# A change to a kernel

A Trainium2 kernel in raw Bass. Each change is traced through the code before it is run; then its result is given, and at the end why.

## The inputs

From the reference program:

~~~python
D_MODEL = 1024
BATCH = 1
SEQ = 256
DEPTH = 2
NORM_EPS = 1e-6
GLA_HEADS = 4
GLA_DV = D_MODEL // 8
GLA_DK = GLA_DV // 2
GLA_LOWRANK = 16
GLA_TAU = 16.0
GLA_CHUNK = 64
NSA_HEADS = 8
NSA_KV_GROUPS = 2
NSA_HEAD_DIM = D_MODEL // 16
CMP_BLOCK = 32
CMP_STRIDE = 16
CMP_HIDDEN = 4 * NSA_HEAD_DIM
SEL_BLOCK = 64
N_SELECT = 8
WINDOW = 512
Q_BLOCK = 128
D_INNER = 2 * D_MODEL
SSM_HEAD_DIM = 64
SSM_HEADS = D_INNER // SSM_HEAD_DIM
SSM_GROUPS = 4
SSM_STATE = 128
CONV_K = 4
SSM_CHUNK = 64
CONV_CH = D_INNER + 2 * SSM_GROUPS * SSM_STATE
FFN_DENSE = ((8 * D_MODEL // 3 + 127) // 128) * 128
N_EXPERTS = 8
TOP_K = 2
FFN_EXPERT = 7 * D_MODEL // 2
N_EVEN = (DEPTH + 1) // 2
N_ODD = DEPTH // 2
HYB_SPLITS = (GLA_HEADS * GLA_DK, GLA_HEADS * GLA_DK, GLA_HEADS * GLA_DV, GLA_LOWRANK, GLA_HEADS * GLA_DV,
              NSA_HEADS * NSA_HEAD_DIM, 6 * NSA_KV_GROUPS * NSA_HEAD_DIM, 3 * NSA_HEADS)
HYB_IN = sum(HYB_SPLITS)
SSM_SPLITS = (D_INNER, CONV_CH, SSM_HEADS)
def setup_inputs(seed=0):
    out = dict(first_inputs(seed))
    for name, value in second_inputs(seed + 1).items():
        if name != "x":
            out[name + "_2"] = value
    return out
def setup_inputs(seed=0):
    import zlib
    import numpy as np
    out = dict(_drawn_inputs(seed))
    spreads = {}
    factors = {'gla_gk_bias': 5.297,
     'nsa_cmp_pe': 4.675,
     'ssm_conv_b': 4.262,
     'ssm_d': 2.986,
     'pre_norm_gain_2': 2.835,
     'post_norm_gain_2': 3.711,
     'b_ada_2': 2.973}
    for name, (base, spread) in spreads.items():
        noise = np.random.default_rng([zlib.crc32(name.encode()), seed]).standard_normal(out[name].shape)
        drawn = base * np.exp(spread * noise) if base else spread * noise
        out[name] = __import__('jax').numpy.asarray(drawn.astype(out[name].dtype))
    for name, factor in factors.items():
        out[name] = (out[name] * factor).astype(out[name].dtype)
    return out
~~~

## The kernel

This version passes the check below. Parts that the changes do not touch are left out, as marked.

~~~python
import math
from collections import namedtuple
from contextlib import ExitStack, nullcontext
import numpy as np
import concourse.bass as bass
from concourse import mybir
F32 = mybir.dt.float32
F32R = mybir.dt.float32r
I32 = mybir.dt.int32
U32 = mybir.dt.uint32
ALU = mybir.AluOpType
ACT = mybir.ActivationFunctionType
AX = mybir.AxisListType
D = 1024
T = 256
NT = 2
KD = 8
EPS = 1e-6
NEG = -1e30
SLOT = 4096
RING = 6
HALF = 2048
QUARTER = 1024
# ... lines 24 to 28 left out
NI = EXPERT_TILES // 2
# ... lines 30 to 39 left out
    at, out = 0, {}
    for name, width in widths:
# ... lines 42 to 48 left out
    at, out = 0, {}
    for name, width in widths:
# ... lines 51 to 60 left out
    def tick(self, sem, name, by=1):
        n = self.reached.get(sem.name, 0) + by
        self.reached[sem.name] = n
        self.brought[name] = (sem, n)
        return sem, by
    def when(self, name):
        return (None, 1) if self.known is None else self.known[name]
# ... lines 68 to 77 left out
class Banks:
# ... lines 79 to 97 left out
        held, self.turn = self.turn[-n:], self.turn[:-n]
        return held
# ... lines 100 to 106 stand in the diff
    "row_spread", "row_copied", "mix_turned", "mix_rounded", "mix_split", "added",
    "proj_out_a", "proj_out_v", "proj_turned",
# ... lines 109 to 117 left out
    "over_landed0", "over_landed1", "over_turned", "over_tensor", "over_vector", "over_scalar",
# ... lines 119 to 122 left out
    def __init__(self, arena, at=0):
        self.arena, self.at = arena, at
# ... lines 125 to 137 left out
        self.S = Semaphores(*(ctx.enter_context(nc.semaphore(n)) for n in SEMAPHORES))
        self.ledger = Ledger()
        self.tick, self.when = self.ledger.tick, self.ledger.when
        CL, CW = const_layout()
        PL, PW = param_layout()
        def sb(name, shape, dt=F32):
            return ctx.enter_context(nc.sbuf_tensor(name, shape, dt))
        self.cst = sb("cst", [128, CW])
        self.par = sb("par", [128, PW])
        self.small = sb("small", [128, 800])
        self.X = sb("X", [128, NT, D])
# ... lines 149 to 156 left out
        self.macc = sb("macc", [128, 3 * D])
        self.mods = sb("mods", [128, 6, 24])
        self.st = sb("st", [128, 64])
# ... lines 160 to 166 left out
        self.C = {n: self.cst[:, a:a + w] for n, (a, w) in CL.items()}
# ... lines 168 to 179 left out
        self.E = MoeSpace(self)
        self.N = SecondSpace(self)
        self.norm_space = NormSpace(self.arena)
        A = Space(self.arena, self.norm_space.end + 2048)
        self.final_space = [A.get(D), A.get(4, 512)]
        self.stream = Stream(self)
# ... lines 186 to 193 left out
        self.squares = 0
# ... lines 195 to 197 left out
        self.xn = A.get(NT, D)
# ... lines 199 to 239 left out
        A.at = mark
# ... lines 241 to 258 left out
        self.sp, self.sp2 = A.get(NT, 32), A.get(NT, 32)
# ... lines 260 to 276 left out
        self.xn = A.get(NT, D)
        self.hx = k.arena[:, A.at:A.at + KD * T].rearrange("p (k n) -> p k n", k=KD)
        A.at = NormSpace(k.arena).end
# ... lines 280 to 284 left out
        after = A.at
# ... lines 286 to 293 left out
        A.at = after
        self.own = [A.get(HALF) for _ in range(2)]
# ... lines 296 to 313 left out
class Stream:
    def __init__(self, k):
        d = k.d
        self.halves, self.first, self.chunks, self.chunk_of = [], {}, [], {}
        self.back = []
        for i in range(6):
# ... lines 320 to 322 left out
            self.back += steps[0:3] + before + steps[3:] + late + [("sum", i, 0)] + [g for g in gates if g not in late]
        self.back += [("rest", 5, 0), ("rest", 5, 1), ("gates", 5, 0)]
        self.at = {}
# ... lines 326 to 334 stand in the diff
            if u + 1 < len(us):
                for j in range(us[u + 1][0] // 2, us[u + 1][0] // 2 + us[u + 1][1] // 2):
                    self.add_slots("dense_gu", d["dense_gu"], j, 1)
# ... lines 338 to 344 stand in the diff
        for q in range(N_EXP * NI + 2):
            if q < N_EXP * NI:
                self.add_slots("moe_gu", d["moe_gu"], q, 1)
# ... lines 348 to 367 stand in the diff
            self.chunks.append((src, width, freed))
def landed(k, key):
    c = k.stream.chunk_of[key]
    return k.landed[c % RING], 16 * (c // RING + 1), k.ring[c % RING]
# ... lines 372 to 382 stand in the diff
        if c == k.stream.chunk_of["half", k.stream.first["second0"]] + SPLITS + RING:
            over_sync(sp, k)
        if c >= RING:
            sp.wait_ge(*k.when(k.stream.chunks[c - RING][2]))
        sp.dma_start(k.ring[c % RING][:, 0:width], src).then_inc(k.landed[c % RING], 16)
    for t in range(NT):
        for c in range(2):
            sp.wait_ge(*k.when(f"s1.added{2 * t + c}"))
            sp.dma_start(k.out[t * 128:(t + 1) * 128, c * 512:(c + 1) * 512], k.X[:, t, c * 512:(c + 1) * 512]).then_inc(S.out_landed, 16)
    sp.wait_ge(S.out_landed, 64)
def split_scalar(a, k, upto):
    while k.at_half["scalar"] <= min(upto, len(k.stream.halves) - 1):
# ... lines 395 to 401 left out
        a.activation(k.high[m % SPLITS][:, 0:w], raw[:, 0:w], ACT.Copy).then_inc(k.S.half_rounded, 1)
def split_vector(v, k, upto):
    while k.at_half["vector"] <= min(upto, len(k.stream.halves) - 1):
        m = k.at_half["vector"]
        k.at_half["vector"] += 1
        src, w = k.stream.halves[m]
# ... lines 408 to 419 left out
def mm(pe, out, a, b, start=True, stop=True):
    return pe.matmul(out, a, b, start=start, stop=stop, skip_group_check=True)
# ... lines 422 to 429 left out
BACK_PAUSE = ("gate", 4, 2 * KD)
def back_vector(v, k):
# ... lines 432 to 436 left out
        return
# ... lines 438 to 444 stand in the diff
        m = k.macc[:, part * D:(part + 1) * D]
        v.wait_ge(sem, value)
        if n == 0:
            v.wait_ge(*when("c.silu" if i == 0 else f"mod{i - 1}.sum" if kind == "step" else f"mod{i - 1}.gates"))
            v.tensor_scalar(m, w[:, :], c, None, ALU.mult).then_inc(*tick(S.mod_stepped, f"mod{i}.step{r}"))
        else:
            v.wait_ge(*when(f"mod{i}.step{before}"))
            v.scalar_tensor_tensor(out=m, in0=w[:, :], scalar=c, in1=m, op0=ALU.mult, op1=ALU.add).then_inc(*tick(S.mod_stepped, f"mod{i}.step{r}"))
    elif kind == "sum":
        bank = k.banks[k.bank_of.get(f"mod{i}.sum", 0)]
        m = k.mods[:, i, 8:16]
        v.wait_ge(*when(f"mod{i}.sum"))
        v.tensor_tensor(k.mods[:, i, 0:16], bank[:, 0:16], bias[:, 0:16], ALU.add).then_inc(*tick(S.mod_ready, f"mod{i}.summed"))
        v.wait_ge(*when(f"mod{i}.summed"))
        v.scalar_tensor_tensor(out=m, in0=m, scalar=1.0, in1=k.V[f"n{i}"], op0=ALU.add, op1=ALU.mult).then_inc(*tick(S.mod_ready, f"mod{i}.ready"))
    else:
        bank = k.banks[k.bank_of.get(f"mod{i}.gates", 0)]
        m = k.mods[:, i, 16:24]
        v.wait_ge(*when(f"mod{i}.gates"))
        v.tensor_tensor(m, bank[:, 16:24], bias[:, 16:24], ALU.add).then_inc(*tick(S.mod_ready, f"mod{i}.{'gated' if i < 4 else 'biased'}"))
        if i >= 4:
            v.wait_ge(*when(f"mod{i}.biased"))
            v.tensor_tensor(m, m, k.V[f"post{i - 4}"], ALU.mult).then_inc(*tick(S.mod_ready, f"mod{i}.gated"))
def back_tensor(pe, k):
# ... lines 469 to 472 left out
    if kind in ("step", "gate", "rest"):
        return
    lo, hi, steps = (0, 16, f"mod{i}.step15") if kind == "sum" else (16, 24, f"mod{i}.step23")
# ... lines 476 to 488 stand in the diff
        step(e, k)
def newton_vector(v, k, name, y, v2, t0):
    S, tick, when = k.S, k.tick, k.when
    v.wait_ge(*when(f"{name}.root"))
    v.reciprocal(y, t0).then_inc(*tick(S.vector_step, f"{name}.b"))
    v.wait_ge(*when(f"{name}.b"))
    v.tensor_tensor(t0, y, v2, ALU.mult).then_inc(*tick(S.vector_step, f"{name}.c"))
    v.wait_ge(*when(f"{name}.c"))
    v.tensor_tensor(t0, t0, y, ALU.mult).then_inc(*tick(S.vector_step, f"{name}.d"))
    v.wait_ge(*when(f"{name}.d"))
    v.tensor_scalar(t0, t0, -0.5, 1.5, ALU.mult, ALU.add).then_inc(*tick(S.vector_step, f"{name}.e"))
    v.wait_ge(*when(f"{name}.e"))
    v.tensor_tensor(y, y, t0, ALU.mult).then_inc(*tick(S.vector_step, f"{name}.y"))
    v.wait_ge(*when(f"{name}.y"))
def root_scalar(a, k, name, t0, v2):
    a.wait_ge(*k.when(f"{name}.mean"))
    a.activation(t0, v2, ACT.Sqrt).then_inc(*k.tick(k.S.norm_rooted, f"{name}.root"))
def fill(pe, k, banks, n):
    bank = banks.borrow(pe, "fill")
# ... lines 508 to 510 left out
def norm_tensor(pe, k, i, banks):
# ... lines 512 to 522 left out
    if i == 0:
        pe.wait_ge(*k.when("mod0.step10"))
        fill(pe, k, k.banks_turn, 5)
        back_until(pe, k, "tensor", 0, "sum")
# ... lines 527 to 533 stand in the diff
        rows = slice(t * 128, (t + 1) * 128)
        bank = k.banks[k.bank_of.get(f"n{i}.{t}.0", 0)]
        a.wait_ge(*when(f"n{i}.turn{t}.0"))
        for j in range(4):
            a.activation(fulls[2 * t][:, j, :], bank[:, j * 128:(j + 1) * 128], ACT.Identity, bias=k.mods[:, i, j:j + 1],
                         scale=k.mods[:, i, 8 + j:9 + j]).then_inc(*tick(S.norm_filled_a, f"n{i}.full{t}.0"))
# ... lines 540 to 553 stand in the diff
        v.wait_ge(*when(f"n{i}.{t}.a"))
# ... lines 555 to 562 stand in the diff
        bank = k.banks[k.bank_of.get(f"n{i}.{t}.1", 0)]
        v.wait_ge(*when(f"n{i}.turn{t}.1"))
# ... lines 565 to 572 left out
def square(a, k, name, t, c, into):
    a.activation(into, k.X[:, t, c * 512:(c + 1) * 512], ACT.Square,
                 accum_out=k.st[:, 56 + 2 * t + c:57 + 2 * t + c]).then_inc(*k.tick(k.S.squared, f"{name}.squared{2 * t + c}"))
# ... lines 576 to 579 left out
        bank = k.banks_turn.take(pe, f"{name}.{c}", f"{name}.copied{c}")
# ... lines 581 to 586 left out
        bank = k.banks[k.bank_of.get(f"{name}.{c}", 0)]
# ... lines 588 to 593 left out
        bank = banks.take(pe, f"{name}.gate.{c}", f"{name}.gate.copied{c}")
# ... lines 595 to 656 left out
def hybrid_tensor(pe, k):
    S, when = k.S, k.when
# ... lines 659 to 665 left out
    for name, width in HYB_ITEMS:
        m = k.stream.at["hyb", name]
        outs = {}
        for q in range(4):
            w = [x.rearrange("p (k n) -> p k n", k=2) for x in half(pe, k, m + q)]
            for n in range(4 if name in FEATURES else 2):
# ... lines 672 to 674 left out
                for kk in range(2):
# ... lines 676 to 679 left out
                    else:
                        last = mm3(pe, outs[n][:, 0:width], [x[:, c, n * 128:(n + 1) * 128] for x in (k.hH, k.hL)], [x[:, kk, :] for x in w],
                                   c == 0, c == 7)
            last.then_inc(S.half_used, 1)
# ... lines 684 to 692 stand in the diff
    while live:
        advance(live)
        back_steps(pe, k, "tensor", 2, ("gates", 1, 0))
    k.back_banks = one
    pe.wait_ge(*when("hyb.low2"))
# ... lines 698 to 706 left out
    pe.wait_ge(*when("hyb.low6"))
    out_tail(pe, k, "hyb", [(m + c, k.rT, c) for c in range(4, 8)])
def item_freed(name, n):
    return (f"rest.vs{n}",) if name == "rest" else (f"{name}.moved{n}",)
# ... lines 711 to 717 stand in the diff
        for q in range(4):
# ... lines 719 to 722 left out
            advance(live)
# ... lines 724 to 729 stand in the diff
    while live:
        advance(live)
    a.activation(k.dtw3[:, :, 0:32], k.dtw[:, :, :], ACT.Copy).then_inc(*k.tick(k.S.small_split, "dtw.high"))
    a.activation(k.row3[:, :, 0:8], k.router, ACT.Copy).then_inc(*k.tick(k.S.small_split, "row3.high"))
    split_scalar(a, k, k.stream.first["hyb_out"] + 3 + SPLITS)
    squares_scalar(a, k, "hyb", k.stream.first["hyb_out"] + 8)
def item_scalar(a, k, name, banks):
    S, tick, Y = k.S, k.tick, k.Y
    if name == "kv":
        for g in range(2):
            a.activation(Y.vc2[0:64, g, :], banks[1][64 * g:64 * g + 64, 0:256], ACT.Copy).then_inc(*tick(S.proj_out_a, "kv.moved1"))
            a.activation(Y.vc2[64:128, g, 0:255], banks[1][64 * g:64 * g + 64, 1:256], ACT.Copy).then_inc(*tick(S.proj_out_a, "kv.moved1"))
        a.activation(Y.keys[:, 1, :], banks[1][:, 256:512], ACT.Copy).then_inc(*tick(S.proj_out_a, "kv.moved1"))
    elif name == "qb":
        a.activation(Y.qb[:, 2:4, :], banks[1][:, :].rearrange("p (a n) -> p a n", a=2), ACT.Copy, scale=0.125).then_inc(*tick(S.proj_out_a, "qb.moved1"))
    elif name == "rest":
        for t in range(NT):
            a.activation(Y.lr[:, t, :], banks[t][:, 256:272], ACT.Copy).then_inc(*tick(S.proj_out_a, f"rest.lr{t}"))
            a.activation(Y.gb[:, t, :], banks[t][:, 272:296], ACT.Exp, scale=-1.0).then_inc(*tick(S.proj_out_a, f"rest.exp{t}"))
    elif name == "qk":
        a.activation(Y.ka, banks[1][:, :].rearrange("p (a n) -> p a n", a=2), ACT.Copy).then_inc(*tick(S.proj_out_a, "qk.moved1"))
    elif name == "va":
        a.activation(Y.va[:, 1, :], banks[1][:, :], ACT.Copy).then_inc(*tick(S.proj_out_a, "va.moved1"))
# ... lines 753 to 755 left out
def hybrid_vector(v, k):
# ... lines 757 to 763 stand in the diff
        for q in range(4):
# ... lines 765 to 769 left out
            back_steps(v, k, "vector", HYB_BACK[name])
# ... lines 771 to 776 stand in the diff
    while live:
        advance(live)
        back_steps(v, k, "vector", 2, ("gates", 1, 0))
    v.wait_ge(*k.when("dtw.high"))
    v.tensor_tensor(k.dtw3[:, :, 32:64], k.dtw[:, :, :], k.dtw3[:, :, 0:32], ALU.subtract).then_inc(*k.tick(k.S.vector_step, "dtw.low"))
    v.wait_ge(*k.when("row3.high"))
    v.tensor_tensor(k.row3[:, :, 8:16], k.router, k.row3[:, :, 0:8], ALU.subtract).then_inc(*k.tick(k.S.vector_step, "row3.low"))
# ... lines 784 to 788 left out
    S, tick, when, Y = k.S, k.tick, k.when, k.Y
# ... lines 790 to 809 left out
        bank = banks.take(pe, f"{name}.mix{c}", f"{name}.low{c}")
# ... lines 811 to 819 left out
        bank = k.banks[k.bank_of.get(f"{name}.mix{c}", 0)]
# ... lines 821 to 825 left out
        bank = k.banks[k.bank_of.get(f"{name}.mix{c}", 0)]
# ... lines 827 to 834 left out
    S, tick, when, Y = k.S, k.tick, k.when, k.Y
    bank = banks.take(pe, "gla.lr", "gla.lrT")
    for t in range(NT):
        pe.wait_ge(*when(f"rest.lr{t}"))
        last = turn(pe, k, bank[0:16, t * 128:(t + 1) * 128], Y.lr[:, t, :])
    last.then_inc(*tick(S.gla_tensor, "gla.lr"))
    yield
    bank = banks.take(pe, "gla.z", "gla.z")
    pe.wait_ge(*when("gla.lrT"))
    for j in range(2):
        last = mm(pe, bank[:, j * 256:(j + 1) * 256], k.gkup[:, j * 128:(j + 1) * 128], Y.lrT[0:16, :])
# ... lines 846 to 848 left out
    bank = banks.take(pe, "gla.ke", "gla.kem")
# ... lines 850 to 857 left out
        bank = banks.take(pe, f"gla.att{t}", f"gla.bounded{t}")
# ... lines 859 to 871 left out
        bank = banks.take(pe, f"gla.state{t}", f"gla.kept{t + 1}")
# ... lines 873 to 882 left out
        bank = banks.take(pe, f"gla.out{t}", f"gla.squared{4 * t + 3}")
# ... lines 884 to 900 left out
    yield from mix_tensor(pe, k, "hyb", Y.mix, (0, 2), after, ("gla.done0", "gla.done1"))
def gla_scalar(a, k):
    S, tick, when, Y = k.S, k.tick, k.when, k.Y
# ... lines 904 to 906 left out
    a.activation(lf, lf, ACT.Exp, scale=-1.0).then_inc(*tick(S.gla_scalar, "gla.exp"))
# ... lines 908 to 912 left out
    for n in range(4):
        s = slice(64 * n, 64 * n + 64)
        for j in range(2):
            a.activation(Y.ke[:, j, s], Y.z[:, j, s], ACT.Exp, bias=Y.z[:, j, 64 * n + 63:64 * n + 64],
                         scale=-1.0).then_inc(*tick(S.gla_scalar, "gla.toend"))
    a.activation(Y.eb, Y.z, ACT.Exp).then_inc(*tick(S.gla_scalar, "gla.eb"))
    a.activation(lf, zf, ACT.Exp, scale=-1.0).then_inc(*tick(S.gla_scalar, "gla.down"))
# ... lines 920 to 927 left out
        bank = k.banks[k.bank_of.get(f"gla.out{t}", 0)]
# ... lines 929 to 940 left out
def gla_vector(v, k):
    S, tick, when, Y = k.S, k.tick, k.when, k.Y
# ... lines 943 to 947 left out
    bank = k.banks[k.bank_of.get("gla.z", 0)]
# ... lines 949 to 975 left out
        bank = k.banks[k.bank_of.get(f"gla.att{t}", 0)]
# ... lines 977 to 985 left out
    for t in range(NT):
        bank = k.banks[k.bank_of.get(f"gla.state{t}", 0)]
        v.wait_ge(*when(f"gla.stated{t}"))
        for n in (2 * t, 2 * t + 1)[0:2 - t]:
            src = bank[:, 256 * (n % 2):256 * (n % 2) + 256].rearrange("p (a b) -> p a b", a=2)
# ... lines 991 to 1021 left out
    S, tick, when, Y = k.S, k.tick, k.when, k.Y
# ... lines 1023 to 1027 left out
            sem, value, w = landed(k, ("cmp", j, q))
# ... lines 1029 to 1034 left out
    bank = banks.take(pe, "cmp.hid", "cmp.hid")
    for c in range(4):
        last = turn(pe, k, bank[:, 32 * c:32 * c + 30], Y.flat_h[0:30, 128 * c:128 * c + 128], 30)
# ... lines 1038 to 1040 left out
    bank = banks.take(pe, "cmp.kv", "cmp.kcT", "cmp.vcm")
# ... lines 1042 to 1046 left out
        last = mm(pe, bank[0:120, 64:128], Y.four[:, h, :], k.cmp2[:, 1, h, :], h == 0, h == 1)
    last.then_inc(*tick(S.cmp_tensor, "cmp.valued"))
    yield
    bank = banks.take(pe, "cmp.s", "cmp.biased")
# ... lines 1051 to 1062 left out
    bank = banks.take(pe, "cmp.p", "cmp.moved")
    pe.wait_ge(*when("cmp.kept"))
    for t in range(NT):
        last = turn(pe, k, bank[0:120, t * 128:(t + 1) * 128], Y.pc[:, t, :])
# ... lines 1067 to 1070 left out
        bank = banks.take(pe, f"cmp.o{t}", f"cmp.done{t}")
# ... lines 1072 to 1076 left out
    yield from gate_tensor(pe, k, "hyb", 0, banks)
def compressed_scalar(a, k):
    S, tick, when, Y = k.S, k.tick, k.when, k.Y
    yield from idle(8)
    a.wait_ge(*when("cmp.used1.3"))
    a.activation(Y.flat_h[0:30, :], k.banks[k.bank_of.get("cmp.flat", 0)][0:30, :], ACT.Copy).then_inc(*tick(S.cmp_scalar, "cmp.flat"))
# ... lines 1083 to 1085 left out
    a.activation(Y.htm, Y.htm, ACT.Exp, scale=-2.0 * math.sqrt(2.0 / math.pi)).then_inc(*tick(S.cmp_scalar, "cmp.exp"))
# ... lines 1087 to 1093 left out
    a.activation(Y.pcT[0:120, :, :], k.banks[k.bank_of.get("cmp.p", 0)][0:120, 0:256].rearrange("p (a b) -> p a b", a=2),
                 ACT.Copy).then_inc(*tick(S.cmp_scalar, "cmp.moved"))
    yield
    yield from idle(3)
    yield from gate_scalar(a, k, "hyb", Y.gate)
def compressed_vector(v, k):
    S, tick, when, Y = k.S, k.tick, k.when, k.Y
# ... lines 1101 to 1107 stand in the diff
                v.wait_ge(*when("cmp.used0.3"))
            else:
                v.wait_ge(*when("kv.moved1"))
                v.wait_ge(*when("kv.moved0"))
            for g in range(2):
                for q in range(2):
                    v.tensor_tensor(Y.win[:, 8 * q:8 * q + 8, 15 * g:15 * g + 15], windows(Y.kc2 if j == 0 else Y.vc2, g, q),
                                    pe_[:, j, 8 * q:8 * q + 8].unsqueeze(2).broadcast_to([128, 8, 15]), ALU.add).then_inc(*tick(S.cmp_vector, f"cmp.win{j}"))
        if n < 9:
            yield
    bank = k.banks[k.bank_of.get("cmp.hid", 0)]
# ... lines 1119 to 1139 left out
    bank = k.banks[k.bank_of.get("cmp.kv", 0)]
# ... lines 1141 to 1184 left out
    S, tick, when = k.S, k.tick, k.when
# ... lines 1186 to 1217 left out
def attend_scalar(a, k, name, A, branches, pairs, before=None):
    S, tick, when = k.S, k.tick, k.when
# ... lines 1220 to 1241 left out
def attend_vector(v, k, name, A, branches, pairs, table, slope, finish, before=None):
    S, tick, when = k.S, k.tick, k.when
# ... lines 1244 to 1276 left out
    Y, when = k.Y, k.when
# ... lines 1278 to 1287 left out
    yield from mix_tensor(pe, k, "hyb", Y.mix, (4, 6), banks, ("nsa.done1.0", "nsa.done1.1"))
# ... lines 1289 to 1292 left out
    S, tick, when, Y = k.S, k.tick, k.when, k.Y
# ... lines 1294 to 1308 left out
def dense_tensor(pe, k):
    S, tick, when = k.S, k.tick, k.when
# ... lines 1311 to 1318 left out
    for u in range(-1, len(us)):
        if u + 1 < len(us):
            for it in range(us[u + 1][1] // 2):
                j = us[u + 1][0] // 2 + it
                outs = [turns.take(pe, f"up{j}.{q}", f"up{j}.gated{q}") for q in range(2)]
                for part in range(4):
                    hi, lo = (x.rearrange("p (k n) -> p k n", k=2) for x in half(pe, k, k.stream.at["dense_gu", j] + part))
                    for q in range(2):
                        for r in range(2):
                            c = 256 * r + 128 * q
                            for kk in range(2):
                                n = 2 * part + kk
# ... lines 1331 to 1337 stand in the diff
                fill(pe, k, turns, 2)
            pe.wait_ge(*when(f"act{f + nt - 1}.low"))
            for kk in range(nt):
                m = k.stream.at["dense_down", f // 2 + kk // 2] + kk % 2
# ... lines 1342 to 1353 left out
def up_scalar(a, k, j):
    S, tick, when = k.S, k.tick, k.when
    a.wait_ge(S.half_used, k.stream.at["dense_gu", j] + 4)
    for q in range(2):
        n = 2 * j + q
        bank = k.banks[k.bank_of.get(f"up{j}.{q}", 0)]
# ... lines 1360 to 1370 left out
    S, tick, when = k.S, k.tick, k.when
    for q in range(2):
        n = 2 * j + q
        bank = k.banks[k.bank_of.get(f"up{j}.{q}", 0)]
# ... lines 1375 to 1407 left out
def dense_vector(v, k):
# ... lines 1409 to 1412 left out
    for u in range(-1, len(us)):
        if u + 1 < len(us):
            for it in range(us[u + 1][1] // 2):
                j = us[u + 1][0] // 2 + it
                for part in range(4):
                    split_vector(v, k, k.stream.at["dense_gu", j] + part + SPLITS)
# ... lines 1419 to 1425 stand in the diff
                if f + kk >= DENSE_TILES - 4:
                    break
                split_vector(v, k, k.stream.at["dense_down", f // 2 + kk // 2] + kk % 2 + SPLITS)
# ... lines 1429 to 1436 left out
def mamba_tensor(pe, k):
    S, tick, when, M = k.S, k.tick, k.when, k.M
    halves, beside = k.banks_turn.only(0, 1, 2, 3), k.banks_turn.only(4, 5, 6, 7)
# ... lines 1440 to 1487 left out
    S, tick, when, M = k.S, k.tick, k.when, k.M
# ... lines 1489 to 1514 left out
    S, tick, when, M = k.S, k.tick, k.when, k.M
# ... lines 1516 to 1542 left out
    S, tick, when, M = k.S, k.tick, k.when, k.M
    bank = banks.take(pe, "dt", "dt.in")
# ... lines 1545 to 1553 left out
    bank = banks.take(pe, "cum", "dt.toend")
# ... lines 1555 to 1557 left out
    mm(pe, bank[:, 64:96], k.C["ones"], M.a[:, 0, :]).then_inc(*tick(S.dt_tensor, "dt.cum"))
# ... lines 1559 to 1561 left out
    S, tick, when, M = k.S, k.tick, k.when, k.M
    a.wait_ge(*when("dt.abs"))
    a.activation(M.sp2, M.sp2, ACT.Exp, scale=-1.0).then_inc(*tick(S.dt_scalar, "dt.exp"))
# ... lines 1565 to 1573 left out
    S, tick, when, M = k.S, k.tick, k.when, k.M
# ... lines 1575 to 1590 left out
    bank = k.banks[k.bank_of.get("cum", 0)]
# ... lines 1592 to 1610 left out
    S, tick, when = k.S, k.tick, k.when
# ... lines 1612 to 1620 left out
def conv_scalar(a, k, j):
    S, tick, when, M = k.S, k.tick, k.when, k.M
# ... lines 1623 to 1625 left out
    for q, (f, n) in enumerate(conv_features(j)):
# ... lines 1627 to 1632 left out
        a.activation(conv_slot(k, f), bank, ACT.Identity, bias=k.V["convb"][:, f:f + 1],
                     scale=cw[:, f, 3:4]).then_inc(*tick(S.conv_in, f"ssm{j}.moved{q // 2}"))
    for i in range(7):
# ... lines 1636 to 1647 left out
        if 0 <= i - 1 < 4:
            dst = conv_slot(k, f)
# ... lines 1650 to 1652 left out
def conv_vector(v, k, j):
# ... lines 1654 to 1656 left out
    for i in range(7):
        if i < 4:
            f, m = features[i]
            dst = conv_slot(k, f)
# ... lines 1661 to 1713 left out
def scan_scalar(a, k):
    S, tick, when, M = k.S, k.tick, k.when, k.M
    for s in range(SCAN_STEPS):
# ... lines 1717 to 1732 left out
        if g is not None and r >= 2:
# ... lines 1734 to 1737 left out
            for j in range(2):
                f = 2 * (r - 2) + j
                a.activation(M.y[g][0][:, f, :], bank[:, j * 256:(j + 1) * 256], ACT.Copy,
                             scale=k.V["gnorm"][:, 4 * g + f:4 * g + f + 1]).then_inc(*tick(S.ssd_rounded, f"y{g}.high{r - 2}"))
# ... lines 1742 to 1813 left out
def moe_tensor(pe, k):
# ... lines 1815 to 1826 left out
    for q in range(n_items + 2):
        e, it = q // NI, q % NI
# ... lines 1829 to 1871 left out
def moe_scalar(a, k):
# ... lines 1873 to 1880 left out
    for q in range(n_items + 2):
        e, it = q // NI, q % NI
# ... lines 1883 to 1906 left out
def moe_vector(v, k):
# ... lines 1908 to 1915 left out
    for q in range(n_items + 2):
        e, it = q // NI, q % NI
# ... lines 1918 to 2053 left out
def gather_scalar(a, k, e):
# ... lines 2055 to 2057 left out
    for q in range(2):
# ... lines 2059 to 2063 left out
        for j in range(4):
            c = 4 * q + j
            a.activation(E.fulls[q][:, j, :], bank[:, j * CAP:(j + 1) * CAP], ACT.Identity, bias=k.mods[:, 3, c:c + 1],
                         scale=k.mods[:, 3, 8 + c:9 + c]).then_inc(*tick(S.gather_filled, f"hg{e}.full{q}"))
# ... lines 2068 to 2135 left out
def scatter_tensor(pe, k, e, t):
    S, tick, when, E = k.S, k.tick, k.when, k.E
    pe.wait_ge(*when(f"gates{e}.moved"))
    for c in range(2):
        bank = k.banks_turn.take(pe, f"sc{e}.{t}.{c}", f"sc{e}.{t}.added{c}")
        pe.wait_ge(*when(f"y{e}.{c}"))
        mm(pe, bank[:, :], E.combT[e % 2][:, t, :], E.y[e % 2][:, c * 512:(c + 1) * 512]).then_inc(*tick(S.scattered, f"sc{e}.{t}.spread{c}"))
# ... lines 2143 to 2151 left out
def over_sync(sp, k):
    S, E, d = k.S, k.E, k.d
    sp.wait_ge(S.stages_ended, k.over_fence)
    value = sp.value_load(k.flag[0:1, 0:1], min_val=0, max_val=2 * T)
    with sp.If(value > 0):
        for e in range(N_EXP):
            for n, (_, src) in enumerate(over_pieces(d, e)):
# ... lines 2159 to 2173 stand in the diff
    value = pe.value_load(k.flag[0:1, 0:1], min_val=0, max_val=2 * T)
    with pe.If(value > 0):
# ... lines 2176 to 2181 left out
        for e in range(N_EXP):
            for n, ((kind, i, h), _) in enumerate(over_pieces(k.d, e)):
                c = 42 * e + n
                pe.wait_ge((S.over_landed0, S.over_landed1)[c % 2], 16 * (c // 2 + 1))
# ... lines 2186 to 2263 left out
def final_vector(v, k):
    S, tick, when = k.S, k.tick, k.when
    for t in range(NT):
        v2, y, t0 = (k.st[:, n + t:n + t + 1] for n in (34, 36, 38))
# ... lines 2268 to 2308 left out
def second_tensor(pe, k, l):
    S, tick, when, N = k.S, k.tick, k.when, k.N
    halves, beside = k.banks_turn.only(0, 1, 2, 3), k.banks_turn.only(6, 7)
# ... lines 2312 to 2387 left out
def second_scalar(a, k, l):
# ... lines 2389 to 2391 left out
    for part in range(2):
        name = f"s{l}.{part}"
        for i in range(4):
# ... lines 2395 to 2399 left out
            if i < 3:
                dst = N.v if i == 2 else N.qkv[i]
# ... lines 2402 to 2444 left out
def second_vector(v, k, l):
# ... lines 2446 to 2448 left out
    for part in range(2):
        name = f"s{l}.{part}"
        for i in range(4):
# ... lines 2452 to 2459 left out
            if i < 3:
                dst = N.v if i == 2 else N.qkv[i]
# ... lines 2462 to 2477 left out
    for t in range(NT):
        vv, t0, yy = (k.st[:, n + 8 * t:n + 8 * t + 1] for n in (34, 35, 36))
# ... lines 2480 to 2511 left out
def second_attend_vector(v, k, l, part):
# ... lines 2513 to 2536 left out
    for c in (4 * part, 4 * part + 2):
        v.wait_ge(*when(f"s{l}.high{c}"))
        v.tensor_tensor(k.rT[1][:, c:c + 2, :], k.banks[k.bank_of.get(f"s{l}.mix{c}", 0)][:, :].rearrange("p (a b) -> p a b", a=2),
                        k.rT[0][:, c:c + 2, :], ALU.subtract).then_inc(*tick(S.mix_split, f"s{l}.low{c}"))
# ... lines 2541 to 2547 stand in the diff
    moe_tensor(pe, k)
# ... lines 2549 to 2551 left out
def on_vector(v, k):
    S, tick, when = k.S, k.tick, k.when
    ex, sc = k.st[:, 0:16], k.st[:, 16:32]
    v.wait_ge(S.params_landed, 16)
    v.wait_ge(*when("c.exp"))
    v.tensor_scalar(ex, ex, 1.0, None, ALU.add).then_inc(*tick(S.vector_step, "c.one"))
    v.wait_ge(*when("c.one"))
    v.reciprocal(ex, ex).then_inc(*tick(S.vector_step, "c.sigmoid"))
    v.wait_ge(*when("c.sigmoid"))
    v.tensor_tensor(sc, k.par[:, 0:16], ex, ALU.mult).then_inc(*tick(S.vector_step, "c.silu"))
# ... lines 2562 to 2567 left out
        second_vector(v, k, l)
def on_scalar(a, k):
# ... lines 2570 to 2576 stand in the diff
                a.wait_ge(*when(f"x.squared{c}"))
            square(a, k, "x", t, c, k.arena[:, c * 512:(c + 1) * 512])
# ... lines 2579 to 2602 left out
def constants():
# ... lines 2604 to 2613 left out
    up = p[:, None] <= p[None, :]
# ... lines 2615 to 2640 left out
def by_k(w):
    return w.reshape(8, 128, -1).transpose(1, 0, 2)
# ... lines 2643 to 2645 left out
def down_items(w, tiles):
    n = (tiles + 3) // 4
    t = w.reshape(tiles, 128, D)
# ... lines 2649 to 2654 stand in the diff
    a["x"] = g["x"][0]
    a["cst"] = constants()
    mod_w = [g["hyb_mod_w"][0], g["dense_mod_w"][0], g["ssm_mod_w"][0], g["moe_mod_w"][0], g["w_ada_2"][0], g["w_ada_2"][1]]
    mod_b = [g["hyb_mod_b"][0], g["dense_mod_b"][0], g["ssm_mod_b"][0], g["moe_mod_b"][0], g["b_ada_2"][0], g["b_ada_2"][1]]
    norms = [g["hyb_norm"][0], g["dense_norm"][0], g["ssm_norm"][0], g["moe_norm"][0], g["pre_norm_gain_2"][0],
# ... lines 2660 to 2666 stand in the diff
    cols.append(g["ssm_conv_w"][0].T.reshape(24, 128, 4).transpose(1, 0, 2).reshape(128, 96))
    cols += [fm(g["ssm_conv_b"][0]), fm(g["ssm_gate_norm"][0])]
    cols.append(g["nsa_cmp_pe"][0].reshape(2, 16, 128).transpose(2, 0, 1).reshape(128, 32))
# ... lines 2670 to 2679 left out
    a["pos"] = g["positions_2"][0].astype(np.int32).reshape(2, 128).T
    w = g["hyb_w_in"][0]
    q, k, v, lr, r, qb, kv, gb = np.split(w, [256, 512, 1024, 1040, 1552, 2064, 2832], axis=1)
# ... lines 2683 to 2689 stand in the diff
    a["dense_down"] = down_items(g["dense_w_down"][0], DENSE_TILES)
    w = g["ssm_w_in"][0]
    a["ssm_w_in"] = w[:, 0:5120].reshape(8, 128, 10, 512).transpose(2, 1, 0, 3).reshape(10, 128, SLOT)
    a["dtw"] = by_k(w[:, 5120:5152])
    a["ssm_w_out"] = down_items(g["ssm_w_out"][0], 16).reshape(4, 128, SLOT)
    a["moe_gu"] = np.concatenate([gu_items(g["moe_w_gu"][0, e], EXPERT_TILES) for e in range(N_EXP)])
# ... lines 2696 to 2701 stand in the diff
    from concourse import mybir as _mybir
    from concourse.bass_utils import run_bass_kernel_spmd as _run
# ... lines 2704 to 2712 left out
~~~

## The check

Each version is built for the chip and then run in the instruction-level simulator with its race detector on. The run must end, and the outputs must be finite and agree with the reference within bounds. A version can fail by a data race, a semaphore race, a deadlock, NaN or inf, wrong values, a read of memory that it has not written, or a refusal by the build. The simulator fills memory that was never written with NaN and refuses most reads of bytes that still belong to an earlier tile.

## Change 1, to the kernel above

~~~diff
--- before.py
+++ after.py
@@ -100,7 +100,7 @@
     def give(self, held):
         self.turn += held
 SEMAPHORES = (
-    "params_landed", "first_landed", "start_landed", "raw_landed0", "raw_landed1", "raw_landed2", "raw_landed3", "raw_landed4", "raw_landed5",
+    "params_landed", "x_landed", "x_scaled", "tables_landed", "start_landed", "raw_landed0", "raw_landed1", "raw_landed2", "raw_landed3", "raw_landed4", "raw_landed5",
     "half_rounded", "half_split", "half_used", "vector_step", "scalar_step", "stages_ended",
     "mod_stepped", "mod_summed", "mod_ready", "small_split",
     "squared", "norm_scaled", "norm_rooted", "norm_turned", "norm_filled_a", "norm_filled_v", "h_rounded", "h_split",
@@ -326,9 +326,9 @@
         at = 0
         for name, n in HYB_ITEMS:
             self.at["hyb", name] = len(self.halves)
-            for q in range(2):
-                self.add("hyb", d["hyb_w_in"][:, at + 4 * n * q:at + 4 * n * (q + 1)], 4 * n)
-            at += 8 * n
+            for q in range(4):
+                self.add("hyb", d["hyb_w_in"][at:at + 256 * n].rearrange("(p n) -> p n", p=128), 2 * n)
+                at += 256 * n
         self.add_slots("hyb_out", d["hyb_w_out"], 0, 2)
         us = units(DENSE_TILES)
         for u in range(-1, len(us)):
@@ -338,7 +338,8 @@
             if u >= 0:
                 for q in range(us[u][1] // 2):
                     self.at["dense_down", us[u][0] // 2 + q] = len(self.halves)
-                    self.add("dense_down", d["dense_down"][u * 128:(u + 1) * 128, q * HALF:(q + 1) * HALF])
+                    for h in range(2):
+                        self.add("dense_down", d["dense_down"][u, 2 * q + h])
         for j in SSM_ORDER:
             self.add_slots("ssm", d["ssm_w_in"], j, 1)
         self.add_slots("ssm_out", d["ssm_w_out"], 0, 4)
@@ -348,20 +349,19 @@
             if q % 2 == 1 and q >= 3:
                 u = (q - 3) // 2
                 self.at["moe_down", u] = len(self.halves)
-                for h in range(2):
-                    self.add("moe_down", d["moe_down"][u * 128:(u + 1) * 128, h * HALF:(h + 1) * HALF])
+                for h in range(4):
+                    self.add("moe_down", d["moe_down"][u, h])
         for l in range(2):
             self.add_slots(f"second{l}", d["w_in2"], 8 * l, 8)
             self.add_slots(f"second_out{l}", d["w_out2"], 2 * l, 2)
-    def add(self, name, src, width=HALF):
+    def add(self, name, src, width=QUARTER):
         self.first.setdefault(name, len(self.halves))
-        w = width // 2
-        self.halves += [(src[:, 0:w], w), (src[:, w:width], w)]
+        self.halves.append((src, width))
     def add_slots(self, name, src, j, n):
         for i in range(j, j + n):
             self.at[name, i] = len(self.halves)
-            for q in range(2):
-                self.add(name, src[i, :, HALF * q:HALF * (q + 1)])
+            for q in range(4):
+                self.add(name, src[i, q])
     def ask(self, key, src, width, freed):
         if key not in self.chunk_of:
             self.chunk_of[key] = len(self.chunks)
@@ -372,11 +372,11 @@
 def on_sync(sp, k):
     S, d = k.S, k.d
     sp.dma_start(k.par[:, :], d["par"]).then_inc(S.params_landed, 16)
+    sp.dma_start(k.X[:, :, :], d["x"].rearrange("(t p) n -> p t n", p=128)).then_inc(S.x_landed, 16)
     for c, (src, width, freed) in enumerate(k.stream.chunks):
         if c == RING:
-            for dst, src_ in ((k.X[:, :, :], d["x"].rearrange("(t p) n -> p t n", p=128)), (k.cst[:, 0:512], d["cst"][:, 0:512])):
-                sp.dma_start(dst, src_).then_inc(S.first_landed, 16)
-        if c == 2 * KD:
+            sp.dma_start(k.cst[:, 0:512], d["cst"][:, 0:512]).then_inc(S.tables_landed, 16)
+        if c == 2 * KD + 10:
             for dst, src_ in ((k.cst[:, 512:], d["cst"][:, 512:]), (k.small[:, :], d["small"]), (k.postok[:, :], d["pos"]),
                               (k.dtw[:, :, :], d["dtw"])):
                 sp.dma_start(dst, src_).then_inc(S.start_landed, 16)
@@ -438,7 +438,7 @@
     S, tick, when = k.S, k.tick, k.when
     mod, bias = k.d["mod"][i], k.V[f"b{i}"]
     if kind in ("step", "gate"):
-        k.stream.ask(("mod", i, r), mod[:, r * QUARTER:(r + 1) * QUARTER], QUARTER, f"mod{i}.step{r}")
+        k.stream.ask(("mod", i, r), mod[r], QUARTER, f"mod{i}.step{r}")
         sem, value, w = landed(k, ("mod", i, r))
         n, part, before = (r // 2, r % 2, r - 2) if kind == "step" else (r - 2 * KD, 2, r - 1)
         c = k.st[:, mod_col(i) + n:mod_col(i) + n + 1]
@@ -476,13 +476,15 @@
     bank = k.back_banks.borrow(pe, f"mod{i}.{kind}" if kind == "sum" else f"mod{i}.gates", f"mod{i}.summed" if kind == "sum" else f"mod{i}.gated")
     pe.wait_ge(*k.when(steps))
     for j in range(lo, hi):
-        last = mm(pe, bank[:, j:j + 1], k.macc[:, j * 128:(j + 1) * 128], k.C["ones"][:, 0:1])
+        last = mm(pe, bank[:, j:j + 128], k.macc[:, j * 128:(j + 1) * 128], k.C["ones"])
     last.then_inc(*k.tick(k.S.mod_summed, f"mod{i}.sum" if kind == "sum" else f"mod{i}.gates"))
 def back_steps(e, k, name, n, limit=None):
     step = back_tensor if name == "tensor" else back_vector
     for _ in range(n):
         if limit is None or k.at_back[name] < k.stream.back.index(limit):
             step(e, k)
+def dense_back(e, k, name, part):
+    back_steps(e, k, name, (0, 2, 1, 1)[part], BACK_PAUSE)
 def back_until(e, k, name, i, kind):
     step = back_tensor if name == "tensor" else back_vector
     while k.at_back[name] <= k.stream.back.index((kind, i, 0)):
@@ -527,7 +529,9 @@
 def norm_scalar(a, k, i):
     S, tick, when = k.S, k.tick, k.when
     fulls = k.norm_space.fulls
-    for t in range(NT):
+    if i == 0:
+        first_norm_scalar(a, k)
+    for t in range(NT if i > 0 else 0):
         root_scalar(a, k, f"n{i}.{t}", k.st[:, 38 + t:39 + t], k.st[:, 34 + t:35 + t])
     a.wait_ge(*when(f"mod{i}.ready"))
     for t in range(NT):
@@ -540,14 +544,27 @@
         for h in range(2):
             a.wait_ge(*when(f"n{i}.full{t}.{h}"))
             a.activation(k.hH[:, 4 * h:4 * h + 4, rows], fulls[2 * t + h], ACT.Copy).then_inc(*tick(S.h_rounded, f"n{i}.high{t}.{h}"))
+def first_norm_vector(v, k):
+    S, tick, when = k.S, k.tick, k.when
+    squares = k.st[:, 56:60].rearrange("p (t c) -> p t c", c=2)
+    v2, y, t0 = (k.st[:, n:n + 2] for n in (34, 36, 38))
+    v.wait_ge(*when("x.squared3"))
+    v.tensor_tensor(v2.unsqueeze(2), squares[:, :, 0:1], squares[:, :, 1:2], ALU.add).then_inc(*tick(S.vector_step, "n0.a"))
+    v.wait_ge(*when("n0.a"))
+    v.tensor_scalar(v2, v2, 1.0 / D, EPS, ALU.mult, ALU.add).then_inc(*tick(S.vector_step, "n0.mean"))
+    newton_vector(v, k, "n0", y, v2, t0)
+def first_norm_scalar(a, k):
+    root_scalar(a, k, "n0", k.st[:, 38:40], k.st[:, 34:36])
+    a.wait_ge(*k.when("n0.y"))
+    for t in range(NT):
+        a.activation(k.norm_space.xn[:, t, :], k.X[:, t, :], ACT.Copy, scale=k.st[:, 36 + t:37 + t]).then_inc(*k.tick(k.S.x_scaled, f"n0.x{t}"))
 def norm_vector(v, k, i, before):
-    if i == 0:
-        back_steps(v, k, "vector", 10)
-    else:
-        back_until(v, k, "vector", i, "sum")
     S, tick, when = k.S, k.tick, k.when
     xn, fulls = k.norm_space.xn, k.norm_space.fulls
-    for t in range(NT):
+    if i == 0:
+        first_norm_vector(v, k)
+    back_until(v, k, "vector", i, "sum")
+    for t in range(NT if i > 0 else 0):
         v2, y, t0 = (k.st[:, n + t:n + t + 1] for n in (34, 36, 38))
         v.wait_ge(*when(f"{before}.squared{2 * t + 1}"))
         v.tensor_tensor(v2, k.st[:, 56 + 2 * t:57 + 2 * t], k.st[:, 57 + 2 * t:58 + 2 * t], ALU.add).then_inc(*tick(S.vector_step, f"n{i}.{t}.a"))
@@ -555,8 +572,6 @@
         v.tensor_scalar(v2, v2, 1.0 / D, EPS, ALU.mult, ALU.add).then_inc(*tick(S.vector_step, f"n{i}.{t}.mean"))
         newton_vector(v, k, f"n{i}.{t}", y, v2, t0)
         v.tensor_scalar(xn[:, t, :], k.X[:, t, :], y, None, ALU.mult).then_inc(*tick(S.norm_scaled, f"n{i}.x{t}"))
-    if i == 0:
-        back_until(v, k, "vector", 0, "sum")
     v.wait_ge(*when(f"mod{i}.ready"))
     for t in range(NT):
         rows = slice(t * 128, (t + 1) * 128)
@@ -684,9 +699,9 @@
             advance(live)
             back_steps(pe, k, "tensor", HYB_BACK[name])
         if name == "kv":
-            pe.wait_ge(S.start_landed, 64)
             live.append(compressed_tensor(pe, k, one))
         elif name == "qb":
+            pe.wait_ge(S.start_landed, 64)
             live.append(hybrid_attend_tensor(pe, k, pairs))
         elif name == "rest":
             live.append(gla_tensor(pe, k, linear, one))
@@ -711,7 +726,6 @@
 def hybrid_scalar(a, k):
     norm_scalar(a, k, 0)
     split_scalar(a, k, SPLITS - 1)
-    a.wait_ge(k.S.start_landed, 64)
     live = []
     for name, _ in HYB_ITEMS:
         m = k.stream.at["hyb", name]
@@ -724,6 +738,7 @@
         if name == "kv":
             live.append(compressed_scalar(a, k))
         elif name == "qb":
+            a.wait_ge(k.S.start_landed, 64)
             live.append(hybrid_attend_scalar(a, k))
         elif name == "rest":
             live.append(gla_scalar(a, k))
@@ -757,7 +772,6 @@
     Y = k.Y
     norm_vector(v, k, 0, "x")
     split_vector(v, k, SPLITS - 1)
-    v.wait_ge(k.S.start_landed, 64)
     live = []
     for name, _ in HYB_ITEMS:
         m = k.stream.at["hyb", name]
@@ -771,6 +785,7 @@
         if name == "kv":
             live.append(compressed_vector(v, k))
         elif name == "qb":
+            v.wait_ge(k.S.start_landed, 64)
             live.append(hybrid_attend_vector(v, k))
         elif name == "rest":
             live.append(gla_vector(v, k))
@@ -1101,7 +1116,7 @@
     pe_ = k.V["pe"].rearrange("p (j m) -> p j m", j=2)
     for n in range(10):
         if n < 8:
-            k.stream.ask(("cmp", n // 4, n % 4), k.d["cmp_w1"][n // 4, :, QUARTER * (n % 4):QUARTER * (n % 4 + 1)], QUARTER, f"cmp.used{n // 4}.{n % 4}")
+            k.stream.ask(("cmp", n // 4, n % 4), k.d["cmp_w1"][n // 4, n % 4], QUARTER, f"cmp.used{n // 4}.{n % 4}")
         if n == 0 or n == 4:
             j = n // 4
             if j == 1:
@@ -1331,7 +1346,7 @@
                                 last = mm3(pe, outs[q][:, 256 * r:256 * r + 256], [x[:, kk, c:c + 128] for x in (hi, lo)],
                                            [x[:, n, :] for x in (k.hH, k.hL)], n == 0 and r == 0, n == 7)
                     last.then_inc(k.S.half_used, 1)
-                    back_steps(pe, k, "tensor", 1, BACK_PAUSE)
+                    dense_back(pe, k, "tensor", part)
         if u >= 0:
             f, nt = us[u]
             if u == len(us) - 1:
@@ -1419,7 +1434,7 @@
                     if part == 0 and done < j:
                         up_vector(v, k, done)
                         done += 1
-                    back_steps(v, k, "vector", 1, BACK_PAUSE)
+                    dense_back(v, k, "vector", part)
         if u >= 0:
             f, nt = us[u]
             for kk in range(nt):
@@ -2159,15 +2174,15 @@
                 c = 42 * e + n
                 if c >= 2:
                     sp.wait_ge(S.over_tensor, c - 1)
-                sp.dma_start(E.own[c % 2][:, :], src).then_inc((S.over_landed0, S.over_landed1)[c % 2], 16)
+                sp.dma_start(E.own[c % 2].rearrange("p (q n) -> p q n", q=2), src.rearrange("q p n -> p q n")).then_inc((S.over_landed0, S.over_landed1)[c % 2], 16)
 def over_pieces(d, e):
     pieces = []
     for u in range(-1, 7):
         if u + 1 < 7:
-            pieces += [(("up", 2 * (u + 1) + it, h), d["moe_gu"][14 * e + 2 * (u + 1) + it, :, HALF * h:HALF * (h + 1)])
+            pieces += [(("up", 2 * (u + 1) + it, h), d["moe_gu"][14 * e + 2 * (u + 1) + it, 2 * h:2 * h + 2])
                        for it in range(2) for h in range(2)]
         if u >= 0:
-            pieces += [(("down", u, h), d["moe_down"][(7 * e + u) * 128:(7 * e + u + 1) * 128, HALF * h:HALF * (h + 1)]) for h in range(2)]
+            pieces += [(("down", u, h), d["moe_down"][7 * e + u, 2 * h:2 * h + 2]) for h in range(2)]
     return pieces
 def over_tensor(pe, k):
     S, tick, when, E = k.S, k.tick, k.when, k.E
@@ -2541,7 +2556,7 @@
         yield
 def on_tensor(pe, k):
     pe.wait_ge(k.S.params_landed, 16)
-    pe.wait_ge(k.S.first_landed, 32)
+    pe.wait_ge(k.S.tables_landed, 16)
     hybrid_tensor(pe, k)
     dense_tensor(pe, k)
     mamba_tensor(pe, k)
@@ -2570,7 +2585,7 @@
     S, tick, when = k.S, k.tick, k.when
     a.wait_ge(S.params_landed, 16)
     a.activation(k.st[:, 0:16], k.par[:, 0:16], ACT.Exp, scale=-1.0).then_inc(*tick(S.scalar_step, "c.exp"))
-    a.wait_ge(S.first_landed, 32)
+    a.wait_ge(S.x_landed, 16)
     for t in range(NT):
         for c in range(2):
             if t == 1:
@@ -2649,6 +2664,9 @@
     if tiles % 4:
         t = np.concatenate([t, np.zeros((4 * n - tiles, 128, D), w.dtype)])
     return t.reshape(n, 4, 128, D).transpose(0, 2, 1, 3).reshape(n * 128, SLOT)
+def in_pieces(w, n):
+    j, p, width = w.shape
+    return w.reshape(j, p, n, width // n).transpose(0, 2, 1, 3)
 def layout(i):
     g = {k: np.asarray(v) for k, v in i.items()}
     a = {}
@@ -2660,7 +2678,7 @@
              g["pre_norm_gain_2"][1]]
     for j in range(6):
         w = mod_w[j].reshape(8, 128, 3, D).transpose(1, 0, 2, 3)
-        a[f"mod{j}"] = np.concatenate([w[:, :, 0:2].reshape(128, -1), w[:, :, 2].reshape(128, -1)], 1)
+        a[f"mod{j}"] = in_pieces(np.concatenate([w[:, :, 0:2].reshape(128, -1), w[:, :, 2].reshape(128, -1)], 1)[None], 24)[0]
     cols = [fm(g["c"][0]), fm(g["c_2"][0])] + [fm(b) for b in mod_b] + [fm(n) for n in norms]
     cols += [fm(g["post_norm_gain_2"][0]), fm(g["post_norm_gain_2"][1]), fm(g["final_norm"]), fm(g["gla_out_norm"][0])]
     cols.append(fm(g["gla_gk_bias"][0]))
@@ -2683,7 +2701,7 @@
     qb = qb.reshape(D, 2, 4, 64).transpose(0, 2, 1, 3).reshape(D, 512)
     kvs = [kv[:, 128 * j:128 * j + 128] for j in range(6)]
     groups = [[kvs[0], kvs[2], kvs[1], kvs[4]], [qb], [kvs[3], kvs[5], lr, gb], [q, k], [v], [r]]
-    a["hyb_w_in"] = np.concatenate([by_k(np.concatenate(gr, 1)).reshape(128, -1) for gr in groups], 1)
+    a["hyb_w_in"] = np.concatenate([in_pieces(by_k(np.concatenate(gr, 1)).reshape(1, 128, -1), 4).ravel() for gr in groups])
     a["cmp_w1"] = g["nsa_cmp_w1"][0].reshape(2, 16, 128, 256).transpose(0, 2, 1, 3).reshape(2, 128, SLOT)
     a["hyb_w_out"] = down_items(g["hyb_w_out"][0], 8).reshape(2, 128, SLOT)
     a["dense_gu"] = gu_items(g["dense_w_gu"][0], DENSE_TILES)
@@ -2696,6 +2714,8 @@
     a["moe_down"] = np.concatenate([down_items(g["moe_w_down"][0, e], EXPERT_TILES) for e in range(N_EXP)])
     a["w_in2"] = np.concatenate([g["w_in_2"][l].reshape(8, 128, 8, 512).transpose(2, 1, 0, 3).reshape(8, 128, SLOT) for l in range(2)])
     a["w_out2"] = np.concatenate([down_items(g["w_out_2"][l], 8).reshape(2, 128, SLOT) for l in range(2)])
+    for n in ("cmp_w1", "hyb_w_out", "dense_gu", "dense_down", "ssm_w_in", "ssm_w_out", "moe_gu", "moe_down", "w_in2", "w_out2"):
+        a[n] = in_pieces(a[n].reshape(-1, 128, SLOT), 4)
     return {n: np.ascontiguousarray(v) for n, v in a.items()}
 def kernel(**inputs):
     import concourse.bacc as _bacc
~~~

### Trace

1. The diff, hunk by hunk:
   - `first_landed` is split into `x_landed` and `tables_landed`, and `x_scaled` is added.
   - `hyb_w_in` becomes flat, read in 128 x 2n pieces.
   - `dense_down`, `moe_down`, the slot tensors, `cmp_w1` and `mod` become piece-major. `add` takes one piece.
   - X's load moves ahead of the chunks. `cst[:, 0:512]` stays at c = 6, and the four start loads move from c = 16 to c = 26.
   - `back_tensor` writes 128 columns per matmul.
   - `dense_back` redistributes back steps as 0, 2, 1, 1.
   - Norm 0 handles both row tiles together in `st[:, 34:40]`, and ScalarE writes `xn`.
   - The `start_landed` waits move to after item `qb`.
   - The overflow loads use 3-D patterns.
   - The host layout gains `in_pieces`.

2. Do the host pieces match the loads?
   - `in_pieces` turns (j, 128, 4096) into (j, 4, 128, 1024). Piece q holds columns 1024q to 1024q+1023, the range the old half-of-half held.
   - `dense_down[u, 2*q + h]` covers columns 2048q + 1024h, as before. `moe_down[u, h]` with four h covers all 4096.
   - `mod`: 16 x 1024 plus 8 x 1024 is 24576 columns, cut into 24. `mod[r]` is the old `r * QUARTER` slice.
   - `cmp_w1[n // 4, n % 4]` matches in the same way.
   - Every step appends as many halves as before (4 per slot, 2 per `dense_down` q, 4 per `moe_down` u), so the `at` indices stand.

3. The flat `hyb_w_in`: group width n gives 8n columns, four pieces of 128 x 2n, 256n elements each. The loader slices `at:at + 256 * n`, splits it as `(p n)` with p = 128, and advances inside the q loop. For `rest`, n = 128+128+16+24 = 296 and the piece is 592 wide, under 1024. `ravel` of the transposed array copies in C order, so piece q is contiguous. This agrees for first, middle and last groups.

4. Overflow pieces: `moe_gu[i, 2h:2h+2]` is (2, 128, 1024), rearranged to p q n. The destination splits 2048 columns as q = 2, n = 1024, with partitions in dim 0. The Trainium skill's rule that an SBUF operand's partitions come from dim 0 alone is kept.

5. Does the wide matmul in `back_tensor` spoil neighbouring sums?
   - For `sum`, j runs 0 to 15. j = 0 writes columns 0 to 127, j = 1 writes 1 to 128, and j = 15 writes 15 to 142.
   - Column 0 is never rewritten. Column 7 is last written by j = 7, and column 15 by j = 15. So column j ends with `macc` block j times column 0 of `ones`, exactly the old value.
   - For `gates`, j = 16 to 23 reaches column 150, inside the 512-column bank.
   - `mm` defaults to `start=True`, so each write overwrites. The Trainium skill states that matmuls complete in program order and PSUM writes land in issue order. VectorE waits on the increment of the last one.
   - Reads remain 0:16 and 16:24, and the bank is borrowed whole until `summed` or `gated`. The values are unchanged.

6. Are all 128 columns of `ones` present then? `mm(pe, bank[:, 64:96], k.C["ones"], ...)` uses it as a 128-column stationary operand, so the width exists. TensorE waits `tables_landed` 16, covering `cst[:, 0:512]`. The table's exact offset is in left-out lines; nothing printed puts it across column 512.

7. Norm 0 by hand.
   - ScalarE waits `x_landed` 16 and issues four squares into `st` columns 56 to 59. VectorE waits `x.squared3`, which is value 4 from one engine in order.
   - `squares[:, :, 0:1]` is columns 56 and 58, and `1:2` is 57 and 59. Both are [128, 2, 1], matching `v2.unsqueeze(2)`.
   - `n0.a`, `n0.mean`, `n0.root`, then b to e and `n0.y` each have a tick and a wait under the same name.
   - `first_norm_scalar` waits `n0.y` and scales tile t by `st[:, 36 + t]`. ScalarE accepts a per-partition scale, and Copy with such a scale already appears in `scan_scalar`.

8. Does `xn` collide with the square scratch in `arena[:, 0:1024]`? If they share addresses, the `xn` write follows `n0.y`, which follows `x.squared3`. The old scratch writes have therefore completed, and the same-engine WAW is fenced through VectorE.

9. Who publishes `n0.x{t}`? ScalarE now ticks it on `x_scaled`; later norms tick `norm_scaled`. The ledger maps the name to whichever semaphore ticked it, so no semaphore gains a second producer. The old per-tile loops for i = 0 become `range(0)`, so no unmatched `n0.0.*` waits remain in the printed lines.

10. Can startup deadlock? SP issues par, X and chunks 0 to 5 without a wait, then the tables at c = 6 before that chunk's wait. VectorE finishes `c.silu`, then the norm, which needs only X and ScalarE. It then runs `back_until`, freeing ring slots. TensorE's `mod0.step10` and step15 waits follow from that. The graph has no back edge.

11. Removing ScalarE's tables wait: could ScalarE or VectorE read `cst[:, 0:512]` early? Before their first TensorE result they touch only X, `par`, `st`, `arena`, `macc` and ring data. After `n0.turn`, or `mod0.sum`, the order runs through TensorE, which waited for the tables.

12. Start loads and moved waits. During `kv`, `live` is empty; during `qb`, only the compressed generators advance, about once for each q, four times.
   - ScalarE's one is in `idle(8)`. VectorE's is at n = 0 to 3, using `V["pe"]` from `par`, and its second window set is at n = 4.
   - TensorE works on the `cmp_w1` chunks; `k.cmp2` comes after `cmp.hid`, beyond eight chunk uses. All three engines then wait 64, before `gkup`, `dtw` or `router` reads.
   - Other reads before the wait would lie in left-out lines.

13. Is c = 26 reached before those waits block? It needs chunk 19 freed, the wait ahead of chunk 25. Chunks 0 to 15 are mod0 steps, and the next are the early `hyb` halves and steps, split before or within `kv`. By the end of `qb`, at least 8 halves plus the lookahead, the back steps and four `cmp` pieces have been asked. SP therefore passes 26 without the waiting engines.

14. `dense_back`: cumulative counts per j are 0, 2, 3, 4 against 1, 2, 3, 4, identical on both engines, with the limit tested before each step. At part 1, VectorE's sum wait needs TensorE's part 1, whose half was split SPLITS ahead. No circular wait appears.

15. Forecast: no failure follows from the printed lines. The riskiest new access is the overlapping 128-column PSUM write, closed by the ascending j loop and `last.then_inc`. Residual risk is in the left-out early readers of the start tables. The expected outcome is a pass.

Verdict before the run: it passes the check (chance of passing: 87 in 100).

### Result

The version passed the check. It also gave the right result on a Trainium2 chip.

## Why change 1 passed

A near version deadlocked:

~~~text
DeadlockException: Deadlock detected!
simulate(): machine quiescent with 43 timeline(s) still parked — deadlock:
  core 0 I-16844: parked on SemWait { wait: SyncWait { sync_type: semaphore, id: 117, ant_name: Some("mod_summed"), wait_mode: sem_ge_imm, wait_value: Some(1), wait_reg: None }, receive_overhead_ns: 7 }
  core 0 I-22238: parked on SemWait { wait: SyncWait { sync_type: semaphore, id: 118, ant_name: Some("mod_ready"), wait_mode: sem_ge_imm, wait_value: Some(2), wait_reg: None }, receive_overhead_ns: 4 }
[cut]
~~~

From that version to this one:

~~~diff
--- before.py
+++ after.py
@@ -101,5 +101,5 @@
         self.turn += held
 SEMAPHORES = (
-    "params_landed", "x_landed", "tables_landed", "start_landed", "raw_landed0", "raw_landed1", "raw_landed2", "raw_landed3", "raw_landed4", "raw_landed5",
+    "params_landed", "x_landed", "x_scaled", "tables_landed", "start_landed", "raw_landed0", "raw_landed1", "raw_landed2", "raw_landed3", "raw_landed4", "raw_landed5",
     "half_rounded", "half_split", "half_used", "vector_step", "scalar_step", "stages_ended",
     "mod_stepped", "mod_summed", "mod_ready", "small_split",
@@ -558,5 +558,5 @@
     a.wait_ge(*k.when("n0.y"))
     for t in range(NT):
-        a.activation(k.norm_space.xn[:, t, :], k.X[:, t, :], ACT.Copy, scale=k.st[:, 36 + t:37 + t]).then_inc(*k.tick(k.S.norm_scaled, f"n0.x{t}"))
+        a.activation(k.norm_space.xn[:, t, :], k.X[:, t, :], ACT.Copy, scale=k.st[:, 36 + t:37 + t]).then_inc(*k.tick(k.S.x_scaled, f"n0.x{t}"))
 def norm_vector(v, k, i, before):
     S, tick, when = k.S, k.tick, k.when
~~~

The easiest place to break is the move of the `xn` scaling for norm 0 from VectorE to ScalarE, while later norms still scale on VectorE with `tick(S.norm_scaled, f"n{i}.x{t}")`.

The deciding rule is in the code. `tick` does `n = self.reached.get(sem.name, 0) + by` and stores that count under the name, so wait values follow the order in which ticks are built. With one producing engine, build order is run order. With two engines, the second engine's counts start above all of the first's. `tick(k.S.x_scaled, f"n0.x{t}")` keeps ScalarE's two ticks on their own counter, 1 and 2.

The near version ticked `norm_scaled` from ScalarE. If VectorE is built first (that order is left out), `n0.x0` takes a value above all later norms' ticks, which cannot come until norm 0 ends.

The message agrees. I-16844 waits for `mod_summed` 1, the value of the first sum, and I-22238 for `mod_ready` 2, which is `mod0.ready` by count. These are likely VectorE in `back_vector`, which waits for `mod0.sum`, and ScalarE in `norm_scalar`. TensorE is likely parked on `n0.x` before its `back_until`. That wait is in left-out lines and its parked line is cut.

The trace in hindsight. The forecast was right. Step 9 decided it: `x_scaled` belongs to ScalarE alone, "so no semaphore gains a second producer". It did not say what a second producer would cost, namely counts handed out in build order. Steps 6, 11, 12 and 13 rested partly on left-out lines: where `ones` lies in the table, early table reads, readers of the start loads, and the order of the first chunks. The pass settles that these made no failure in the run; the chip gave the right result as well.

To carry over. When work moves to another engine, check whether its semaphore still counts ticks from the old one; if wait values come from a counter filled while building, two producing engines can leave an early wait with a value that only later work reaches.
